# A change to a kernel

A Trainium2 kernel in Tile. Each change is traced through the code before it is run; then its result is given, and at the end why.

## The inputs

From the reference program:

~~~python
D_MODEL = 1024
BATCH = 1
SEQ = 512
DEPTH = 2
GRID_W = 64
CTX_LEN = 256
HEAD_DIM = 64
NA_HEADS = 8
NA_WIDTH = NA_HEADS * HEAD_DIM
WIN_R = 8
WIN_C = 16
GQA_Q_HEADS = 8
GQA_KV_HEADS = 2
GQA_GROUP = GQA_Q_HEADS // GQA_KV_HEADS
GQA_WIDTH = GQA_Q_HEADS * HEAD_DIM
GQA_KV_WIDTH = GQA_KV_HEADS * HEAD_DIM
Q_BLOCK = 128
ROPE_THETA = 10000.0
ROT_AXIS = HEAD_DIM // 2
EPS = 1e-6
SPLIT_SIZES = (NA_WIDTH, NA_WIDTH, GQA_KV_WIDTH, GQA_KV_WIDTH,
               NA_WIDTH, GQA_WIDTH, NA_WIDTH, GQA_WIDTH, D_MODEL, D_MODEL)
KV_COLS = 2 * NA_WIDTH + 2 * GQA_KV_WIDTH
IN_COLS = sum(SPLIT_SIZES)
kernel_name = "hybrid_na_gqa_prefix_dit"
_drawn_inputs = setup_inputs
def setup_inputs(seed: int = 0) -> dict:
    key = jax.random.key(seed)
    ks = jax.random.split(key, 16)
    f32 = jnp.float32
    nrm = lambda k, shape, s: jax.random.normal(k, shape, f32) * s
    return {
        "x": nrm(ks[0], (BATCH, SEQ, D_MODEL), 1.0),
        "c": nrm(ks[1], (BATCH, D_MODEL), 1.0),
        "ctx": nrm(ks[2], (BATCH, CTX_LEN, D_MODEL), 1.0),
        "c_ctx": nrm(ks[3], (D_MODEL,), 1.0),
        "w_ada": nrm(ks[4], (DEPTH, D_MODEL, 3 * D_MODEL), D_MODEL ** -0.5),
        "b_ada": nrm(ks[5], (DEPTH, 3 * D_MODEL), 0.02),
        "norm_g": 1.0 + nrm(ks[6], (DEPTH, D_MODEL), 0.05),
        "w_in": nrm(ks[7], (DEPTH, D_MODEL, IN_COLS), D_MODEL ** -0.5),
        "q_norm_a": 1.0 + nrm(ks[8], (DEPTH, HEAD_DIM), 0.05),
        "k_norm_a": 1.0 + nrm(ks[9], (DEPTH, HEAD_DIM), 0.05),
        "q_norm_b": 1.0 + nrm(ks[10], (DEPTH, HEAD_DIM), 0.05),
        "k_norm_b": 1.0 + nrm(ks[11], (DEPTH, HEAD_DIM), 0.05),
        "rpb": nrm(ks[12], (DEPTH, NA_HEADS, 2 * WIN_R - 1, 2 * WIN_C - 1), 0.1),
        "w_o_a": nrm(ks[13], (DEPTH, NA_WIDTH, D_MODEL), NA_WIDTH ** -0.5),
        "w_o_b": nrm(ks[14], (DEPTH, GQA_WIDTH, D_MODEL), GQA_WIDTH ** -0.5),
        "w_out": nrm(ks[15], (DEPTH, D_MODEL, D_MODEL), D_MODEL ** -0.5),
    }
def setup_inputs(seed=0):
    import zlib
    import numpy as np
    out = dict(_drawn_inputs(seed))
    spreads = {}
    factors = {'b_ada': 3.645,
     'norm_g': 3.98,
     'q_norm_a': 8.0,
     'k_norm_a': 8.0,
     'q_norm_b': 8.0,
     'k_norm_b': 8.0,
     'rpb': 8.0}
    for name, (base, spread) in spreads.items():
        noise = np.random.default_rng([zlib.crc32(name.encode()), seed]).standard_normal(out[name].shape)
        drawn = base * np.exp(spread * noise) if base else spread * noise
        out[name] = __import__('jax').numpy.asarray(drawn.astype(out[name].dtype))
    for name, factor in factors.items():
        out[name] = (out[name] * factor).astype(out[name].dtype)
    return out
~~~

## The kernel

This version passes the check below. Parts that the changes do not touch are left out, as marked.

~~~python
from contextlib import ExitStack
import concourse.bass as bass
import concourse.tile as tile
from concourse import mybir
from concourse._compat import with_exitstack
F32 = mybir.dt.float32
F32R = mybir.dt.float32r
AF = mybir.ActivationFunctionType
ALU = mybir.AluOpType
AX = mybir.AxisListType.X
DM = 1024
NLAT = 512
# ... lines 13 to 15 left out
GRID_W = 64
ROWS = 8
KT = DM // 128
# ... lines 19 to 25 stand in the diff
    return ap.bitcast(F32R)
# ... lines 27 to 34 stand in the diff
    cp = es.enter_context(tc.tile_pool(name="cp", bufs=1))
# ... lines 36 to 42 stand in the diff
        uid[0] += 1
# ... lines 44 to 64 stand in the diff
    xs1 = drp.tile([NLAT, DM], F32, name="xs1")
    def x_src(t):
# ... lines 67 to 94 stand in the diff
    G.memset(ones, 1.0)
    cth = stp.tile([16, 128], F32, name="cth")
    S.activation(cth, crow, AF.Tanh, scale=0.5)
    csl = stp.tile([16, 128], F32, name="csl")
# ... lines 99 to 115 stand in the diff
    def mod_finish(l, sums, k0, k1):
        for v in range(2):
            sh, sc = modc[:, l, v, k0:k1], modc[:, l, v, 8 + k0:8 + k1]
            V.tensor_tensor(sh, sums[:, 0, :, v], gcol[:, 16 * l + k0:16 * l + k1], ALU.add)
            V.tensor_tensor(sc, sums[:, 1, :, v], gcol[:, 16 * l + 8 + k0:16 * l + 8 + k1], ALU.add)
            V.tensor_scalar(sc, sc, 1.0, 32.0, ALU.add, ALU.mult)
            V.tensor_tensor(sc, sc, gcol[:, 32 + 8 * l + k0:32 + 8 * l + k1], ALU.mult)
    def ada_half(half, pool):
        row = pool.tile([4, 2, 512], F32, tag="row", name=nm("row"), bufs=1)
        for part in range(2):
            pt = psw()
            c0 = 1024 * part + 512 * half
            for k in range(KT):
                w = pool.tile([128, 512], F32, tag="rawx", name=nm("rawx"), bufs=8)
                nc.sync.dma_start(w, w_ada[0, 128 * k:128 * k + 128, c0:c0 + 512])
                hi = wp.tile([128, 512], F32R, tag="whi", name=nm("whi"))
                S.copy(hi, w)
                lo = wp.tile([128, 512], F32R, tag="wlo", name=nm("wlo"))
                (G if k % 3 == 2 else V).tensor_tensor(lo, w, F(hi), ALU.subtract)
# ... lines 135 to 141 stand in the diff
                            row[:, part, 128 * f:128 * f + 128], ident[0:4, 0:4])
        sums = pool.tile([128, 2, 4, 2], F32, tag="sums", name=nm("sums"))
        pv = pt.rearrange("p (a f v) -> p a f v", a=2, f=4)
        V.tensor_copy(sums, pv[:, :, :, 0:2])
        V.tensor_tensor(sums, sums, pv[:, :, :, 2:4], ALU.add)
        mod_finish(0, sums, 4 * half, 4 * half + 4)
    def ada_steps(l, col0, nv, pool, done):
        st = {}
        def step(k):
            if k == 0:
                st["a"] = [pool.tile([128, 512], F32, tag=f"acc{v}", name=nm("acc"), bufs=1) for v in range(nv)]
            w = pool.tile([128, 512], F32, tag="rawb", name=nm("rawb"), bufs=2)
            nc.sync.dma_start(w, w_ada[l, 128 * k:128 * k + 128, col0:col0 + 512])
            for v, a in enumerate(st["a"]):
                if k == 0:
                    V.tensor_scalar(a, w, scol[:, k, v:v + 1], None, ALU.mult)
                else:
                    V.scalar_tensor_tensor(a, w, scol[:, k, v:v + 1], a, ALU.mult, ALU.add)
            if k == KT - 1:
                done(st["a"])
        return [lambda k=k: step(k) for k in range(KT)]
    def ada_cols(l, pool):
        sums = cp.tile([128, 2, 8, 2], F32, name=nm("sums"), tag="sums")
# ... lines 165 to 171 stand in the diff
                                 ones[:, 0:1], start=True, stop=True)
                f0 = 4 * (ch % 2)
                V.tensor_copy(sums[:, ch // 2, f0:f0 + 4, :], pt.rearrange("p (f v) -> p f v", v=2))
                if ch == 3:
                    mod_finish(l, sums, 0, 8)
            res += ada_steps(l, 512 * ch, 2, pool, done)
        return res
    def ada_gate(l, pool, nv):
        gv = pool.tile([128, nv, DM], F32, tag="gate", name=nm("gate"), bufs=1)
        brow = pool.tile([128, DM], F32, tag="brow", name=nm("brow"), bufs=1)
        nc.sync.dma_start(brow, b_ada[l:l + 1, 2048:3072].to_broadcast([128, DM]))
        res = []
# ... lines 184 to 190 stand in the diff
                    V.tensor_scalar(g, g, 0.5, None, ALU.mult)
            res += ada_steps(l, 2048 + 512 * ch, nv, pool, done)
        return gv, res
    def rstd(ss, n, eps_n, w):
        a = sp.tile([128, 8], F32, tag="rsa", name=nm("rsa"))
        G.tensor_scalar(a[:, :w], ss, eps_n, None, ALU.add)
        b = sp.tile([128, 8], F32, tag="rsb", name=nm("rsb"))
        G.tensor_tensor(b[:, :w], a[:, :w], ehalf[:, :w], ALU.pow)
        return b[:, :w]
    def make_hx(l, t, xt, hx, pool):
        full = pool.tile([128, 8, 128], F32, tag="full", name=nm("full"), bufs=2)
# ... lines 202 to 213 stand in the diff
                kk = 4 * h + k
                S.activation(full[:, kk, :], pt[:, 128 * k:128 * k + 128], AF.Identity,
                             bias=modc[:, l, v, kk:kk + 1], scale=modc[:, l, v, 8 + kk:9 + kk])
            hi = hx[0][h].rearrange("p (k n) -> p k n", k=4)[:, :, 128 * t:128 * t + 128]
            lo = hx[1][h].rearrange("p (k n) -> p k n", k=4)[:, :, 128 * t:128 * t + 128]
# ... lines 219 to 233 stand in the diff
            (S.copy if h else V.tensor_copy)(d, pt.rearrange("p (k n) -> p k n", k=4))
    def start_mod(k, yT, hx):
        d = yT[k // 4].rearrange("p (k n) -> p k n", k=4)[:, k % 4, :]
        for v, (n0, n1) in enumerate(((0, 512), (512, 768))):
            V.tensor_scalar(d[:, n0:n1], d[:, n0:n1], modc[:, 0, v, 8 + k:9 + k], modc[:, 0, v, k:k + 1],
                            ALU.mult, ALU.add)
# ... lines 240 to 248 stand in the diff
            S.copy(hi[:, :n], raw[:, :n])
            lo = wp.tile([128, 512], F32R, tag="wlo", name=nm("wlo"))
            e = lo_eng(k)
            e.tensor_tensor(lo[:, :n], raw[:, :n], F(hi[:, :n]), ALU.subtract)
            res.append((hi, lo))
        return res
    pool_lo = lambda k: G
    mix_lo = lambda k: V if k % 2 == 1 else G
    def hx_k(hx, part, k):
        return hx[part][k // 4].rearrange("p (k n) -> p k n", k=4)[:, k % 4, :]
    def mm3(ps, lhs, rhs, first, last):
# ... lines 260 to 272 stand in the diff
        nk = len(w)
        for k in range(nk):
            hi, lo = a(0, k), a(1, k)
# ... lines 276 to 286 stand in the diff
        return rstd(ss[:, :nh], nh, HD * EPS, nh)
    def mul_heads(dst, ps, rs, nh):
        V.tensor_tensor(dst.rearrange("p (h d) -> p h d", d=64),
                        ps.rearrange("p (h d) -> p h d", d=64),
                        rs.unsqueeze(2).to_broadcast([128, nh, 64]), ALU.mult)
    def evac_na(dst):
        def f(t, ps):
            rs = head_rstd(ps, 8)
            mul_heads(dst[:, 512 * t:512 * t + 512], ps, rs, 8)
        return f
    def split_v(ps, hi, lo, hi_src=None):
        S.copy(R(hi), ps)
        V.tensor_tensor(R(lo), ps, hi, ALU.subtract)
    def evac_va(dsts):
        def f(t, ps):
            d = dsts[t // 3].rearrange("p (t n) -> p t n", t=3)[:, t % 3, :]
            d = d.rearrange("p (r q d) -> p r q d", q=4, d=64)
            s = ps.rearrange("p (r e d) -> p r e d", e=2, d=64)
            hi, lo = d[:, :, 0:4:3, :], d[:, :, 1:3, :]
            split_v(s, hi, lo)
# ... lines 307 to 332 stand in the diff
        grow = (gbc[:, 2 * l, :], gk8)
        with tc.tile_pool(name=f"rot{l}", bufs=1) as rp:
            cosn = rp.tile([128, 2, 4, 64], F32, name=nm("cosn"))
            nc.sync.dma_start(cosn, rope)
            for i in range(2):
# ... lines 338 to 353 stand in the diff
            tok_proj(w, 512, a_hx, t, evac_va(va))
            run(bg, per_bg)
        qa = big("qa")
        w = load_w(W, C_AQ, 512, KT, mix_lo)
        for t in range(qt):
            tok_proj(w, 512, a_hx, t, evac_na(qa))
# ... lines 360 to 366 stand in the diff
                st = {}
                def evac(f, n0, n1, ps):
                    d = dst.rearrange("p (f n) -> p f n", f=4)[:, f, n0:n1]
                    S.activation(d, ps, AF.Tanh, scale=0.5)
                    V.scalar_tensor_tensor(d, d, 1.0, ps, ALU.add, ALU.mult)
                def ld():
                    st["w"] = load_w(W, col0, 512, KT, pool_lo)
                res = [ld]
                for f in range(4):
                    for n0, n1 in spans:
                        res.append(lambda f=f, n0=n0, n1=n1: chan_proj(st["w"], f, a_hx, n0, n1, evac))
                return res
            def g_pieces(col0, dst):
                st = {}
# ... lines 381 to 383 left out
                def ld():
                    st["w"] = load_w(W, col0, 512, KT, pool_lo)
                res = [ld]
                for f in range(4):
# ... lines 388 to 399 stand in the diff
                    else:
                        T.transpose(pt[:, c0:c0 + 128], src, ident)
                hi = att["p"].tile([128, 512], F32R, tag="pth", name=nm("pth"))
                lo = att["p"].tile([128, 512], F32R, tag="ptl", name=nm("ptl"))
                S.copy(hi[:, n0:n1], pt[:, n0:n1])
                V.tensor_tensor(lo[:, n0:n1], pt[:, n0:n1], F(hi[:, n0:n1]), ALU.subtract)
                return hi, lo
# ... lines 407 to 413 stand in the diff
            def split_rows(src, hi, lo, g):
                if len(src.shape) == 3:
                    hi, lo = (a.rearrange("p (s n) -> p s n", n=64) for a in (hi, lo))
                if g is None:
                    S.copy(hi, src)
                    V.tensor_tensor(lo, src, F(hi), ALU.subtract)
                else:
                    S.activation(hi, src, AF.Copy, scale=g)
                    V.scalar_tensor_tensor(lo, src, g, F(hi), ALU.mult, ALU.subtract)
            def rows(a, half):
                return a[64 * half:64 * half + 64]
            def stage_k(ps, c0, c1, kh, kl, g):
# ... lines 426 to 429 left out
            def stage_q(ps, c0, c1, qs, g, half):
                for e in range(2):
                    gg = None if g is None else rows(g, e)
                    split_rows(rows(ps, e), rows(qs[e], half(e))[:, c0:c1], rows(qs[e], 1 - half(e))[:, c0:c1], gg)
            def k_tiles():
                kh = [att["p"].tile([128, 768], F32R, tag=f"kh{e}", name=nm("kh"), bufs=1) for e in range(2)]
                kl = [att["p"].tile([128, 768], F32R, tag=f"kl{e}", name=nm("kl"), bufs=1) for e in range(2)]
                for e in range(2):
                    V.tensor_scalar(rows(kl[e], 1 - e).rearrange("p (a b) -> p a b", b=128),
                                    rows(ones, 1 - e).unsqueeze(1).to_broadcast([64, 6, 128]),
                                    0.0, None, ALU.mult)
                return kh, kl
            def q_tiles():
                n = 768 if first else 512
# ... lines 444 to 450 stand in the diff
            def scores(ps, q, kh, kl, cuts):
                for c0, n, sl in cuts:
                    T.matmul(ps[:, c0:c0 + n], q, sl(kh), start=True, stop=False)
                    T.matmul(ps[:, c0:c0 + n], q, sl(kl), start=False, stop=True)
            def cut(a, b):
                return lambda k: k[:, a:b]
            def ctx_scores(q, kh, kl):
                pss = ps_score()
                for i in range(2):
                    scores(pss, q[:, 512 + 128 * i:640 + 128 * i], kh, kl,
                           [(256 * i, 256, cut(512, 768))])
                mx = sp.tile([128, 2], F32, tag="mx", name=nm("mx"), bufs=4)
                V.tensor_reduce(mx, pss.rearrange("p (i n) -> p i n", i=2), AX, ALU.max, negate=True)
                p = p_tile()
                r = sp.tile([128, 2], F32, tag="r", name=nm("r"), bufs=4)
                for i in range(2):
                    S.activation(p[:, 256 * i:256 * i + 256], pss[:, 256 * i:256 * i + 256], AF.Exp,
                                 bias=mx[:, i:i + 1], accum_out=r[:, i:i + 1])
                softmax_tail(p, 512, r, [(0, 256), (256, 512)])
                return p
            def ctx_values(p, vsl, dst, e):
# ... lines 472 to 478 stand in the diff
                head_out(po, e, dst)
# ... lines 480 to 494 stand in the diff
            bedg = att["p"].tile([128, 512], F32, tag="bedg", name=nm("bedg"), bufs=1)
            V.memset(bint[:, 256:512], 0.0)
# ... lines 497 to 499 left out
            def load_bias(h):
                nc.sync.dma_start(bint[:, 0:256], bias_int[l, h])
                for i in range(2):
                    nc.sync.dma_start(bedg[64 * i:64 * i + 64, 128 * i:128 * i + 128],
                                        bias_edge[l, h, 64 * i:64 * i + 64])
            def na_stage(j, kh, kl):
                qs = q_tiles()
                cs = slice(128 * j, 128 * j + 128)
# ... lines 508 to 521 stand in the diff
                return qs
            def na_scores(h, q, kh, kl):
                load_bias(h)
                ps_ = []
                for i in range(4):
                    pss = ps_score()
                    qi = q[:, 128 * i:128 * i + 128]
                    if i == 0:
                        scores(pss, qi, kh, kl, [(0, 128, cut(0, 128)), (128, 384, cut(384, 768))])
                    else:
                        o = 128 * (i - 1)
                        step = 512 - o
                        def sl(k, o=o, step=step):
                            a = k[:, o:o + 256]
                            return bass.AP(tensor=a.tensor, offset=a.offset,
                                           ap=[a.ap[0], [step, 2], [1, 256]])
                        for kk, b in ((kh, True), (kl, False)):
                            T.matmul(pss.rearrange("p (s n) -> p s n", s=2), qi, sl(kk), start=b, stop=not b)
                    p = p_tile()
                    mx = sp.tile([128, 2], F32, tag="mx", name=nm("mx"), bufs=4)
                    V.tensor_tensor_reduce(p[:, :512], pss, bedg if i == 0 else bint, -1.0, 3e38,
                                           ALU.add, ALU.min, mx[:, 0:1])
# ... lines 544 to 550 stand in the diff
                pe, p0, p1, p2 = ps_
                e = h % 2
# ... lines 553 to 559 stand in the diff
                        [(pe[:, c0:c0 + 128], None)]
                        + [(pp[:, c0:c0 + 128], 64 + 128 * i) for i, pp in enumerate((p0, p1, p2))])
                    T.matmul(po, vsl(4 + k), hi, start=k == 0, stop=False)
                    T.matmul(po, vsl(4 + k), lo, start=False, stop=False)
                hi, lo = transpose_split([(pe[:, 0:128], None), (p0[:, 0:128], 64), (p0[:, 128:256], 192),
                                          (p1[:, 0:128], 320)], 0, 448)
                for a in (hi, lo):
                    T.matmul(po[:, 0:192], vsl(0), a[:, 0:192], start=False, stop=False)
                    T.matmul(po[:, 64:320], vsl(1), a[:, 192:448], start=False, stop=False)
                hi, lo = transpose_split([(pe[:, 128:256], None), (p1[:, 128:256], 64), (p2[:, 0:128], 192),
# ... lines 570 to 576 left out
            def pipeline(fill, scores_of, values_of):
                per = -(-len(fill) // 8)
                prev = None
                for h in range(8):
                    st = scores_of(h)
# ... lines 582 to 589 left out
            def na_first(h):
# ... lines 591 to 595 left out
                return ps_, ctx_scores(q, akh[e], akl[e]) if first else None
            def values_of(dst, f):
                def g(h, st):
                    vsl = f(h, st[0])
                    if first:
                        e = h % 2
                        zv = dst.rearrange("p (f n) -> p f n", f=4)
                        ctx_values(st[1], vsl, zv[64 * e:64 * e + 64, h // 2, 512:768], e)
                return g
# ... lines 605 to 611 stand in the diff
                rs = head_rstd(ps[:, 0:128], 2)
                if t < 4:
# ... lines 614 to 618 left out
                S.copy(R(d[:, :, 0, :]), s)
                S.copy(R(d[:, :, 2, :]), s)
                V.tensor_tensor(R(d[:, :, 1, :]), s, d[:, :, 0, :], ALU.subtract)
            w = load_w(W, C_BKV, 256, KT, mix_lo)
            for t in range(6):
                tok_proj(w, 256, a_hx, t, evac_bkv)
            qb = big("qb")
            w = load_w(W, C_BQ, 512, KT, mix_lo)
            def evac_bq(t, ps):
# ... lines 628 to 631 left out
                else:
                    rope_heads(d, ps, rs, 8, gbc[:, 2 * l, :], None)
# ... lines 634 to 639 stand in the diff
            gkh, gkl = k_tiles()
            load_k(lambda t: kb[:, t, :], gkh, gkl, None)
            qv = qb.rearrange("p (t n) -> p t n", t=6)
            def gq_stage(j):
# ... lines 644 to 650 stand in the diff
                return qs
            def gq_scores(q, kh, kl):
                ps_ = []
                for i in range(4):
                    pss = ps_score(768)
                    scores(pss, q[:, 128 * i:128 * i + 128], kh, kl,
                           [(0, 512, cut(0, 512)), (512, 256, cut(512, 768))])
                    p = p_tile()
                    mx = sp.tile([128, 2], F32, tag="mx", name=nm("mx"), bufs=4)
# ... lines 660 to 673 stand in the diff
                    T.matmul(po, vsl(k), hi, start=k == 0, stop=False)
                    T.matmul(po, vsl(k), lo, start=False, stop=k == 5)
                zv = zb.rearrange("p (f n) -> p f n", f=4)
                head_out(po, e, zv[64 * e:64 * e + 64, h // 2, 0:512])
                return vsl
            def gq_first(h):
# ... lines 680 to 684 left out
                return ps_, ctx_scores(q, gkh[kv], gkl[kv]) if first else None
            run(fill, 1 + len(spans))
# ... lines 687 to 693 stand in the diff
            fill = g_pieces(C_GB, tgb[0]) + g_pieces(C_GA + 512, tga[1]) + g_pieces(C_GB + 512, tgb[1])
            per_bg = -(-len(bg) // len(fill))
            while fill:
                run(fill, 1)
                run(bg, per_bg)
            run(bg, len(bg))
            def hilo(src, name):
                hi, lo = big(name + "h"), big(name + "l")
                sv = src.rearrange("p (f n) -> p f n", f=4)
                hv = hi.rearrange("p (f n) -> p f n", f=4)
                lv = lo.rearrange("p (f n) -> p f n", f=4)
# ... lines 705 to 712 left out
            for half in range(2):
                ta = tga[half].rearrange("p (f n) -> p f n", f=4)
# ... lines 715 to 735 left out
            for t in range(nt):
                xt = xv[t // 3][:, t % 3, :]
# ... lines 738 to 740 left out
            for n in range(2):
                w = load_w(w_out[l], 512 * n, 512, KT, mix_lo)
                def evac_o(t, ps, n=n):
                    cs = slice(512 * n, 512 * n + 512)
                    t1 = mp.tile([128, 512], F32, tag="t1", name=nm("t1"), bufs=2)
                    V.tensor_tensor(t1, ps, gv[:, 0 if t < 4 else 1, cs], ALU.mult)
                    xt = xts[t]
                    V.tensor_tensor(xt[:, cs], xt[:, cs], t1, ALU.add)
                    if not first:
                        nc.sync.dma_start(o_lat[16 * t:16 * t + 16][:, :, cs], xt[:, cs])
# ... lines 751 to 786 stand in the diff
    inside = (du >= 0) & (du <= 15)
    ro = kr[None, :] - qr[:, None] + 7
    d['bias_int'] = np.where(inside, rpb[:, :, ro, np.where(inside, du, 0) + 7], np.float32(NEG))
    co = kc[None, :128] - qc[:, None] + 15
    co[64:] = kc[None, :128] - (qc[64:, None] - 8) + 7
    d['bias_edge'] = rpb[:, :, ro[:, :128], co]
    half = 16
    inv = (1.0 / (np.float32(10000.0) ** (np.arange(half, dtype=np.float32) / np.float32(half)))).astype(np.float32)
    tok = np.arange(NLAT)
    row, col = (tok % 8).astype(np.float32), (tok // 8).astype(np.float32)
# ... lines 797 to 806 left out
def kernel(**inputs):
# ... lines 808 to 815 left out
    for name in _INS:
        a = _np.ascontiguousarray(inputs[name])
        arrays[f"in_{name}_dram"] = a
        args.append(nc.dram_tensor(f"in_{name}_dram", a.shape, _mybir.dt.from_np(a.dtype), kind="ExternalInput").ap())
    for i, (shape, dtype) in enumerate(_OUTS):
        dt = _mybir.dt.from_np(_np.dtype(dtype))
        args.append(nc.dram_tensor(f"out_{i}_dram", shape, dt, kind="ExternalOutput").ap())
# ... lines 823 to 827 left out
~~~

## The check

Each version is built for the chip and then run in the instruction-level simulator with its race detector on. The run must end, and the outputs must be finite and agree with the reference within bounds. A version can fail by a data race, a semaphore race, a deadlock, NaN or inf, wrong values, a read of memory that it has not written, or a refusal by the build. The simulator fills memory that was never written with NaN and refuses most reads of bytes that still belong to an earlier tile. Tile gives a tile its slot at its first write; tiles of one tag take their slots in the order in which the code first writes them, while other ready work may be reordered; a deadlock over slots is found when the kernel is built.

## Change 1, to the kernel above

~~~diff
--- before.py
+++ after.py
@@ -19,7 +19,9 @@
 EPS = 1e-6
 NEG = -1.0e30
 NP_NA = 8
-NP_GQ = 8
+NP_GQ = 7
+NA_POOL = (1, 3)
+GQ_POOL = (3,)
 C_AK, C_AV, C_BKV, C_AQ, C_BQ, C_AZ, C_BZ, C_GA, C_GB = (
     0, 512, 1024, 1280, 1792, 2304, 2816, 3328, 4352)
 def R(ap):
@@ -27,8 +29,7 @@
 def F(ap):
     return ap.bitcast(F32)
 @with_exitstack
-def hybrid_kernel(es: ExitStack, tc, x, c, ctx, c_ctx, w_ada, b_ada, norm_g, w_in,
-                  q_norm_a, k_norm_a, q_norm_b, k_norm_b, w_o_a, w_o_b, w_out,
+def hybrid_kernel(es: ExitStack, tc, x, ctx, cvec, w_ada, b_ada, small, gvec, w_in, w_o_a, w_o_b, w_out,
                   bias_int, bias_edge, rope, ident_d, out):
     nc = tc.nc
     V, S, G, T = nc.vector, nc.scalar, nc.gpsimd, nc.tensor
@@ -36,7 +37,6 @@
     bigp = es.enter_context(tc.tile_pool(name="bigp", bufs=9))
     wp = es.enter_context(tc.tile_pool(name="wp", bufs=8))
     sp = es.enter_context(tc.tile_pool(name="sp", bufs=3))
-    ps_w = es.enter_context(tc.tile_pool(name="ps_w", bufs=3, space=bass.MemoryType.PSUM))
     drp = es.enter_context(tc.tile_pool(name="drp", bufs=1, space=bass.MemoryType.DRAM))
     uid = [0]
     def nm(s):
@@ -44,21 +44,18 @@
         return f"{s}_{uid[0]}"
     def big(name):
         return bigp.tile([128, 3072], F32, tag="big", name=nm(name))
-    px = [None, 0]
-    def open_px():
-        st = ExitStack()
-        px[0] = st.enter_context(tc.tile_pool(name=nm("px"), bufs=5, space=bass.MemoryType.PSUM))
-        def close():
-            st.close()
-            px[0] = None
-        return close
-    def psw(n=512):
-        px[1] += 1
-        if px[0] is not None and px[1] % 8 >= 3:
-            t = px[0].tile([128, 512], F32, tag="x", name=nm("psx"))
-        else:
-            t = ps_w.tile([128, 512], F32, tag="w", name=nm("psw"))
-        return t[:, :n]
+    pm = {}
+    es.callback(lambda: pm["es"].close())
+    def open_ps(**kinds):
+        if "es" in pm:
+            pm["es"].close()
+        pm["es"] = ExitStack()
+        for kind, (bufs, cols) in kinds.items():
+            pool = tc.tile_pool(name=nm("ps" + kind), bufs=bufs, space=bass.MemoryType.PSUM)
+            pm[kind] = (pm["es"].enter_context(pool), cols)
+    def psw(n=512, kind="w"):
+        pool, cols = pm[kind]
+        return pool.tile([128, cols], F32, tag=kind, name=nm("ps" + kind))[:, :n]
     x0, ctx0 = x[0], ctx[0]
     x_lat = x0.rearrange("(r c) d -> c r d", c=GRID_W)
     o_lat = out[0].rearrange("(r c) d -> c r d", c=GRID_W)
@@ -67,28 +64,25 @@
         if t < 4:
             return x_lat[16 * t:16 * t + 16]
         return ctx0[(t - 4) * 128:(t - 3) * 128, :]
-    close_px = open_px()
+    es_n = ExitStack()
+    open_ps(w=(6, 512), t=(2, 512))
     ident = cp.tile([128, 128], F32, name="ident")
     nc.sync.dma_start(ident, ident_d)
     st_es = ExitStack()
     stp = st_es.enter_context(tc.tile_pool(name="stp", bufs=1))
     crow = stp.tile([16, 128], F32, name="crow")
-    nc.sync.dma_start(crow[0:8], c[0].rearrange("(k p) -> k p", p=128))
-    nc.sync.dma_start(crow[8:16], c_ctx.rearrange("(k p) -> k p", p=128))
-    stg = stp.tile([56, 128], F32, name="stg")
-    for l in range(2):
-        nc.sync.dma_start(stg[16 * l:16 * l + 16], b_ada[l, 0:2048].rearrange("(k p) -> k p", p=128))
-        nc.sync.dma_start(stg[32 + 8 * l:40 + 8 * l], norm_g[l].rearrange("(k p) -> k p", p=128))
-        for i, gv in enumerate((q_norm_a, k_norm_a)):
-            r = 48 + 4 * l + 2 * i
-            nc.sync.dma_start(stg[r:r + 1, 0:64], gv[l:l + 1, :])
-            nc.sync.dma_start(stg[r:r + 1, 64:128], gv[l:l + 1, :])
-            nc.sync.dma_start(stg[r + 1:r + 2, 0:64], gv[l:l + 1, :])
-            nc.sync.dma_start(stg[r + 1:r + 2, 64:128], gv[l:l + 1, :])
+    nc.sync.dma_start(crow, cvec)
+    stg = stp.tile([52, 128], F32, name="stg")
+    nc.sync.dma_start(stg, small)
     gbc = cp.tile([128, 4, 64], F32, name="gbc")
-    for l in range(2):
-        for i, gv in enumerate((q_norm_b, k_norm_b)):
-            nc.sync.dma_start(gbc[:, 2 * l + i, :], gv[l:l + 1, :].to_broadcast([128, 64]))
+    hx0 = [[big("hx") for _ in range(2)] for _ in range(2)]
+    yT = [big("yT") for _ in range(2)]
+    xts0 = []
+    npool = es_n.enter_context(tc.tile_pool(name="nrm", bufs=2))
+    for t in range(6):
+        xt = npool.tile([128, DM], F32, tag="x", name=nm("x"), bufs=6)
+        nc.sync.dma_start(xt, x_src(t))
+        xts0.append(xt)
     ehalf = cp.tile([128, 8], F32, name="ehalf")
     G.memset(ehalf, -0.5)
     ones = cp.tile([128, 128], F32, name="ones")
@@ -99,17 +93,16 @@
     V.scalar_tensor_tensor(csl, cth, 1.0, crow, ALU.add, ALU.mult)
     V.tensor_scalar(csl, csl, 0.5, None, ALU.mult)
     scol = cp.tile([128, 8, 2], F32, name="scol")
-    pt = psw(16)
+    pt = psw(16, "t")
     T.transpose(pt, csl, ident[0:16, 0:16])
     V.tensor_copy(scol, pt.rearrange("p (v k) -> p k v", v=2))
     sc4 = cp.tile([128, 8, 4], F32R, name="sc4")
     V.tensor_copy(sc4[:, :, 0:2], scol)
     V.tensor_tensor(sc4[:, :, 2:4], scol, F(sc4[:, :, 0:2]), ALU.subtract)
-    gcol = cp.tile([128, 56], F32, name="gcol")
-    pt = psw(56)
-    T.transpose(pt, stg, ident[0:56, 0:56])
+    gcol = cp.tile([128, 52], F32, name="gcol")
+    pt = psw(52, "t")
+    T.transpose(pt, stg, ident[0:52, 0:52])
     V.tensor_copy(gcol, pt)
-    st_es.close()
     modc = cp.tile([128, 2, 2, 16], F32, name="modc")
     def raw_tile():
         return wp.tile([128, 512], F32, tag="raw", name=nm("raw"), bufs=3)
@@ -135,7 +128,7 @@
                 T.matmul(pt[0:4], sc4[:, k, :], hi, start=k == 0, stop=False)
                 T.matmul(pt[0:4], sc4[:, k, :], lo, start=False, stop=k == KT - 1)
             S.copy(row[:, part, :], pt[0:4])
-        pt = psw(32)
+        pt = psw(32, "t")
         for part in range(2):
             for f in range(4):
                 T.transpose(pt[:, 16 * part + 4 * f:16 * part + 4 * f + 4],
@@ -165,7 +158,7 @@
         res = []
         for ch in range(4):
             def done(accs, ch=ch):
-                pt = psw(8)
+                pt = psw(8, "t")
                 for v in range(2):
                     for f in range(4):
                         T.matmul(pt[:, 2 * f + v:2 * f + v + 1], accs[v][:, 128 * f:128 * f + 128],
@@ -184,7 +177,7 @@
         for ch in range(2):
             def done(accs, ch=ch):
                 for v in range(nv):
-                    pt = psw()
+                    pt = psw(512, "t")
                     T.matmul(pt, ones, accs[v], start=True, stop=True)
                     g = gv[:, v, 512 * ch:512 * ch + 512]
                     V.tensor_tensor(g, pt, brow[:, 512 * ch:512 * ch + 512], ALU.add)
@@ -202,12 +195,12 @@
         ss = sp.tile([128, 1], F32, tag="ss1", name=nm("ss1"))
         S.activation(full.rearrange("p a b -> p (a b)"), xt, AF.Square, accum_out=ss)
         rs = rstd(ss, 1, DM * EPS, 1)
-        y = xt
+        y = pool.tile([128, DM], F32, tag="y", name=nm("y"), bufs=1)
         V.tensor_scalar(y, xt, rs, None, ALU.mult)
         v = 0 if t < 4 else 1
         full = pool.tile([128, 8, 128], F32, tag="full", name=nm("full"), bufs=2)
         for h in range(2):
-            pt = psw()
+            pt = psw(512, "t")
             for k in range(4):
                 T.transpose(pt[:, 128 * k:128 * k + 128], y[:, 512 * h + 128 * k:512 * h + 128 * k + 128], ident)
             for k in range(4):
@@ -219,15 +212,14 @@
             V.tensor_copy(R(hi), full[:, 4 * h:4 * h + 4, :])
             V.tensor_tensor(R(lo), full[:, 4 * h:4 * h + 4, :], hi, ALU.subtract)
     def start_y(t, pool, yT):
-        xt = pool.tile([128, DM], F32, tag="x", name=nm("x"), bufs=6)
-        nc.sync.dma_start(xt, x_src(t))
+        xt = xts0[t]
         junk = pool.tile([128, DM], F32, tag="junk", name=nm("junk"), bufs=1)
         ss = sp.tile([128, 1], F32, tag="ss1", name=nm("ss1"))
         S.activation(junk, xt, AF.Square, accum_out=ss)
         rs = rstd(ss, 1, DM * EPS, 1)
         V.tensor_scalar(xt, xt, rs, None, ALU.mult)
         for h in range(2):
-            pt = psw()
+            pt = psw(512, "t")
             for k in range(4):
                 T.transpose(pt[:, 128 * k:128 * k + 128], xt[:, 512 * h + 128 * k:512 * h + 128 * k + 128], ident)
             d = yT[h].rearrange("p (k n) -> p k n", k=4)[:, :, 128 * t:128 * t + 128]
@@ -240,9 +232,9 @@
         hi, lo = hx_k(hx, 0, k), hx_k(hx, 1, k)
         S.copy(R(hi), d)
         (G if k % 3 == 2 else V).tensor_tensor(R(lo), d, hi, ALU.subtract)
-    def load_w(src, col0, n, nk, lo_eng):
+    def load_w(src, col0, n, nk, lo_eng, k0=0):
         res = []
-        for k in range(nk):
+        for k in range(k0, k0 + nk):
             raw = raw_tile()
             nc.sync.dma_start(raw[:, :n], src[128 * k:128 * k + 128, col0:col0 + n])
             hi = wp.tile([128, 512], F32R, tag="whi", name=nm("whi"))
@@ -260,13 +252,14 @@
         T.matmul(ps, lhs[0], rhs[0], start=first, stop=False)
         T.matmul(ps, lhs[0], rhs[1], start=False, stop=False)
         T.matmul(ps, lhs[1], rhs[0], start=False, stop=last)
+    def tok_mm(ps, w, n, a, t, k0, k1):
+        for k in range(k0, k1):
+            hi, lo = a(0, k), a(1, k)
+            mm3(ps, (R(hi[:, 128 * t:128 * t + 128]), R(lo[:, 128 * t:128 * t + 128])),
+                (w[k][0][:, :n], w[k][1][:, :n]), k == 0, k == KT - 1)
     def tok_proj(w, n, a, t, evac):
         ps = psw(n)
-        nk = len(w)
-        for k in range(nk):
-            hi, lo = a(0, k), a(1, k)
-            mm3(ps, (R(hi[:, 128 * t:128 * t + 128]), R(lo[:, 128 * t:128 * t + 128])),
-                (w[k][0][:, :n], w[k][1][:, :n]), k == 0, k == nk - 1)
+        tok_mm(ps, w, n, a, t, 0, KT)
         evac(t, ps)
     def chan_proj(w, f, a, n0, n1, evac):
         ps = psw(n1 - n0)
@@ -276,11 +269,12 @@
             mm3(ps, (w[k][0][:, 128 * f:128 * f + 128], w[k][1][:, 128 * f:128 * f + 128]),
                 (R(hi[:, n0:n1]), R(lo[:, n0:n1])), k == 0, k == nk - 1)
         evac(f, n0, n1, ps)
+    hp = {}
     def run(fill, n):
         for _ in range(min(n, len(fill))):
             fill.pop(0)()
     def head_rstd(ps, nh):
-        sq = sp.tile([128, 512], F32, tag="sq", name=nm("sq"), bufs=2)
+        sq = hp["p"].tile([128, 512], F32, tag="sq", name=nm("sq"), bufs=2)
         S.activation(sq[:, :64 * nh], ps, AF.Square)
         ss = sp.tile([128, 8], F32, tag="ss8", name=nm("ss8"))
         V.tensor_reduce(ss[:, :nh], sq[:, :64 * nh].rearrange("p (h d) -> p h d", d=64), AX, ALU.add)
@@ -307,26 +301,50 @@
         return f
     def rope_heads(dst, ps, rs, nh, ta, tb):
         n = 64 * nh
-        y = sp.tile([128, 512], F32, tag="sq", name=nm("ry"), bufs=2)
+        y = hp["p"].tile([128, 512], F32, tag="ry", name=nm("ry"), bufs=3)
         mul_heads(y[:, :n], ps, rs, nh)
         yv = y[:, :n].rearrange("p (h d) -> p h d", d=64)
         dv = dst.rearrange("p (h d) -> p h d", d=64)
-        G.tensor_tensor(dv, yv, ta.unsqueeze(1).to_broadcast([128, nh, 64]), ALU.mult)
+        V.tensor_tensor(dv, yv, ta.unsqueeze(1).to_broadcast([128, nh, 64]), ALU.mult)
         if tb is not None:
             G.tensor_tensor(yv, yv, tb.unsqueeze(1).to_broadcast([128, nh, 64]), ALU.mult)
             dg = dst.rearrange("p (g s j) -> p g s j", s=2, j=16)
             yg = y[:, :n].rearrange("p (g s j) -> p g s j", s=2, j=16)
             G.tensor_tensor(dg, dg, yg[:, :, ::-1, :], ALU.add)
-    def layer(l, hx, nxt):
+    def layer(l, hx, nxt, mid):
         first = l == 0
         ntok = NTOK if first else NLAT
         qt = 6 if first else 4
         a_hx = lambda part, k: hx_k(hx, part, k)
         spans = [(0, 512), (512, 768)] if first else [(0, 512)]
         W = w_in[l]
-        gq = gcol[:, 48 + 4 * l:49 + 4 * l]
+        gq = gcol[:, 48 + 2 * l:49 + 2 * l]
         gk = cp.tile([128, 1], F32, name=nm("gk"))
-        V.tensor_scalar(gk, gcol[:, 50 + 4 * l:51 + 4 * l], 8.0, None, ALU.mult)
+        V.tensor_scalar(gk, gcol[:, 49 + 2 * l:50 + 2 * l], 8.0, None, ALU.mult)
+        bgp_es = ExitStack()
+        ka = big("ka")
+        if first:
+            w = load_w(W, C_AK, 512, 4, mix_lo)
+            pss = []
+            for t in range(5):
+                pss.append(psw())
+                tok_mm(pss[t], w, 512, a_hx, t, 0, 4)
+            mid()
+            w += load_w(W, C_AK, 512, 4, mix_lo, 4)
+            hp["p"] = bgp_es.enter_context(tc.tile_pool(name=f"cp{l}", bufs=1))
+            ev = evac_na(ka)
+            for t in range(5):
+                tok_mm(pss[t], w, 512, a_hx, t, 4, 8)
+                ev(t, pss[t])
+            tok_proj(w, 512, a_hx, 5, ev)
+            bg = ada_cols(1, hp["p"])
+        else:
+            hp["p"] = bgp_es.enter_context(tc.tile_pool(name=f"cp{l}", bufs=1))
+            w = load_w(W, C_AK, 512, KT, mix_lo)
+            for t in range(6):
+                tok_proj(w, 512, a_hx, t, evac_na(ka))
+            bg = []
+        per_bg = -(-len(bg) // (6 + qt))
         tabs = cp.tile([128, 2, 2, 4, 64], F32, name="tabs", tag="tabs")
         gk8 = cp.tile([128, 64], F32, name="gk8", tag="gk8")
         G.tensor_scalar(gk8, gbc[:, 2 * l + 1, :], 8.0, None, ALU.mult)
@@ -338,16 +356,6 @@
                 for j in range(2):
                     G.tensor_tensor(tabs[:, i, j], cosn[:, j],
                                     grow[i].unsqueeze(1).to_broadcast([128, 4, 64]), ALU.mult)
-        bgp_es = ExitStack()
-        bg = []
-        if first:
-            bg = ada_cols(1, bgp_es.enter_context(tc.tile_pool(name="bgp", bufs=1)))
-        per_bg = -(-len(bg) // (12 + qt))
-        ka = big("ka")
-        w = load_w(W, C_AK, 512, KT, mix_lo)
-        for t in range(6):
-            tok_proj(w, 512, a_hx, t, evac_na(ka))
-            run(bg, per_bg)
         va = [big("va0"), big("va1")]
         w = load_w(W, C_AV, 512, KT, mix_lo)
         for t in range(6):
@@ -360,7 +368,6 @@
             run(bg, per_bg)
         run(bg, len(bg))
         bgp_es.close()
-        px_close[0]()
         att = {}
         if True:
             def z_pieces(col0, dst):
@@ -388,12 +395,17 @@
                     for n0, n1 in spans:
                         res.append(lambda f=f, n0=n0, n1=n1: chan_proj(st["w"], f, a_hx, n0, n1, evac))
                 return res
-            def softmax_tail(p, n, r, pieces):
+            def softmax_tail(p, n, r, pieces, eng=None):
                 V.reciprocal(r, r)
                 for i, (c0, c1) in enumerate(pieces):
-                    V.tensor_scalar(p[:, c0:c1], p[:, c0:c1], r[:, i:i + 1], 0.5, ALU.mult, ALU.mult)
+                    if eng is None:
+                        V.tensor_scalar(p[:, c0:c1], p[:, c0:c1], r[:, i:i + 1], 0.5, ALU.mult, ALU.mult)
+                    else:
+                        G.tensor_scalar(r[:, i:i + 1], r[:, i:i + 1], 0.5, None, ALU.mult)
+                        G.tensor_tensor(p[:, c0:c1], p[:, c0:c1],
+                                        r[:, i:i + 1].to_broadcast([128, c1 - c0]), ALU.mult)
             def transpose_split(blocks, n0=0, n1=512):
-                pt = psw()
+                pt = psw(512, "t")
                 for src, c0 in blocks:
                     if c0 is None:
                         T.transpose(pt.rearrange("p (s n) -> p s n", n=64)[:, 0:8:7, :], src, ident)
@@ -407,7 +419,7 @@
             def head_out(po, e, dst):
                 n = dst.shape[-1]
                 m, o = 64 * e, 64 * (1 - e)
-                t1 = sp.tile([128, 512], F32, tag="sq", name=nm("ho"), bufs=2)
+                t1 = att["p"].tile([128, 512], F32, tag="ho", name=nm("ho"), bufs=1)
                 S.copy(t1[m:m + 64, :n], po[o:o + 64, :n])
                 V.tensor_tensor(t1[m:m + 64, :n], po[m:m + 64, :n], t1[m:m + 64, :n], ALU.add)
                 G.tensor_tensor(dst, dst, t1[m:m + 64, :n], ALU.mult)
@@ -444,7 +456,7 @@
                 return [att["p"].tile([128, n], F32R, tag=f"qs{e}", name=nm("qs"), bufs=1) for e in range(2)]
             def load_k(src, kh, kl, g):
                 for t0, t1 in ((0, 4), (4, 6)):
-                    pt = psw(128 * (t1 - t0))
+                    pt = psw(128 * (t1 - t0), "t")
                     for t in range(t0, t1):
                         T.transpose(pt[:, 128 * (t - t0):128 * (t - t0) + 128], src(t), ident)
                     stage_k(pt, 128 * t0, 128 * t1, kh, kl, g)
@@ -472,7 +484,7 @@
                 hi, lo = transpose_split(
                     [(p[:, 256 * i + 128 * k:256 * i + 128 * k + 128], 256 * k + 128 * i)
                      for k in range(2) for i in range(2)])
-                po = psw(256)
+                po = psw(256, "v")
                 for k in range(2):
                     T.matmul(po, vsl(4 + k), hi[:, 256 * k:256 * k + 256], start=k == 0, stop=False)
                     T.matmul(po, vsl(4 + k), lo[:, 256 * k:256 * k + 256], start=False, stop=k == 1)
@@ -480,15 +492,14 @@
             def p_tile():
                 return att["p"].tile([128, att["w"]], F32, tag="p", name=nm("p"), bufs=att["np"])
             def ps_score(n=512):
-                return att["ps"].tile([128, max(512, att["psw"])], F32, tag="s", name=nm("pss"))[:, :n]
-            def open_att(name, width, n_p, n_s, w_s):
+                return psw(n, "s")
+            def open_att(name, width, n_p):
                 st = ExitStack()
                 att["p"] = st.enter_context(tc.tile_pool(name=name, bufs=2))
-                att["ps"] = st.enter_context(tc.tile_pool(name=name + "s", bufs=n_s, space=bass.MemoryType.PSUM))
-                att["pv"] = st.enter_context(tc.tile_pool(name=name + "v", bufs=1, space=bass.MemoryType.PSUM))
-                att["w"], att["np"], att["psw"] = width, n_p, w_s
+                att["w"], att["np"] = width, n_p
                 return st
-            na_es = open_att(f"na{l}", 512, NP_NA, 4, 512)
+            open_ps(w=(2, 512), t=(2, 512), s=(3, 512), v=(1, 512))
+            na_es = open_att(f"na{l}", 512, NP_NA)
             za = big("za")
             fill = z_pieces(C_AZ, za)
             bint = att["p"].tile([128, 512], F32, tag="bint", name=nm("bint"), bufs=1)
@@ -508,14 +519,14 @@
                 kv = ka.rearrange("p (t n) -> p t n", t=6)
                 qv = qa.rearrange("p (t n) -> p t n", t=6)
                 load_k(lambda t: kv[:, t, cs], kh, kl, gk)
-                pt = psw()
+                pt = psw(512, "t")
                 for t in range(4):
                     T.transpose(pt[:, 128 * t:128 * t + 128], qv[:, t, cs], ident)
                 stage_q(pt[:, 64:448], 128, 512, qs, gq, lambda e: e)
                 ends = pt.rearrange("p (s n) -> p s n", n=64)[:, 0:8:7, :]
                 stage_q(ends, 0, 128, qs, gq, lambda e: e)
                 if first:
-                    pt = psw(256)
+                    pt = psw(256, "t")
                     for t in range(2):
                         T.transpose(pt[:, 128 * t:128 * t + 128], qv[:, 4 + t, cs], ident)
                     stage_q(pt, 512, 768, qs, gq, lambda e: e)
@@ -544,7 +555,7 @@
                     r = sp.tile([128, 2], F32, tag="r", name=nm("r"), bufs=4)
                     S.activation(p[:, :512], p[:, :512], AF.Exp, bias=mx[:, 0:1], scale=-1.0,
                                  accum_out=r[:, 0:1])
-                    softmax_tail(p, 512, r[:, 0:1], [(0, 512)])
+                    softmax_tail(p, 512, r[:, 0:1], [(0, 512)], G if i in NA_POOL else None)
                     ps_.append(p)
                 return ps_
             def na_values(h, ps_):
@@ -553,7 +564,7 @@
                 def vsl(t):
                     d = va[t // 3].rearrange("p (t n) -> p t n", t=3)[:, t % 3, :]
                     return R(d[:, 128 * h:128 * h + 128])
-                po = att["pv"].tile([128, 512], F32, tag="v", name=nm("pv"))
+                po = psw(512, "v")
                 for k in range(2):
                     c0 = 256 + 128 * k
                     hi, lo = transpose_split(
@@ -605,7 +616,9 @@
             run(fill, 1 + len(spans))
             pipeline(fill, na_first, values_of(za, na_values))
             na_es.close()
-            gq_es = open_att(f"gq{l}", 768, NP_GQ, 2, 1024)
+            open_ps(w=(5, 512), t=(3, 512))
+            bp_es = ExitStack()
+            hp["p"] = bp_es.enter_context(tc.tile_pool(name=f"bp{l}", bufs=2))
             vb = big("vb")[:, 0:2304].rearrange("p (t h n) -> p t h n", t=6, h=2)
             kb = big("kb")[:, 0:768].rearrange("p (t n) -> p t n", t=6)
             def evac_bkv(t, ps):
@@ -634,6 +647,9 @@
             for t in range(qt):
                 tok_proj(w, 512, a_hx, t, evac_bq)
             zb = big("zb")
+            bp_es.close()
+            gq_es = open_att(f"gq{l}", 768, NP_GQ)
+            open_ps(w=(1, 512), t=(2, 512), s=(2, 1024), v=(1, 512))
             tga = [big("tga0"), None]
             tgb = [None, None]
             fill = z_pieces(C_BZ, zb) + g_pieces(C_GA, tga[0])
@@ -644,7 +660,7 @@
                 qs = q_tiles()
                 cs = slice(128 * j, 128 * j + 128)
                 for t0, t1 in ((0, 4), (4, 6)) if first else ((0, 4),):
-                    pt = psw(128 * (t1 - t0))
+                    pt = psw(128 * (t1 - t0), "t")
                     for t in range(t0, t1):
                         T.transpose(pt[:, 128 * (t - t0):128 * (t - t0) + 128], qv[:, t, cs], ident)
                     stage_q(pt, 128 * t0, 128 * t1, qs, None, lambda e: j // 2)
@@ -660,14 +676,14 @@
                     V.tensor_reduce(mx[:, 0:1], pss, AX, ALU.max, negate=True)
                     r = sp.tile([128, 2], F32, tag="r", name=nm("r"), bufs=4)
                     S.activation(p, pss, AF.Exp, bias=mx[:, 0:1], accum_out=r[:, 0:1])
-                    softmax_tail(p, 768, r[:, 0:1], [(0, 768)])
+                    softmax_tail(p, 768, r[:, 0:1], [(0, 768)], G if i in GQ_POOL else None)
                     ps_.append(p)
                 return ps_
             def gq_values(h, ps_):
                 e, kv = h % 2, h // 4
                 def vsl(t):
                     return R(vb[:, t, kv, 64 * e:64 * e + 128])
-                po = att["pv"].tile([128, 512], F32, tag="v", name=nm("pv"))
+                po = psw(512, "v")
                 for k in range(6):
                     hi, lo = transpose_split([(pp[:, 128 * k:128 * k + 128], 128 * i)
                                               for i, pp in enumerate(ps_)])
@@ -687,7 +703,7 @@
             pipeline(fill, gq_first, values_of(zb, gq_values))
             gq_es.close()
         with tc.tile_pool(name=f"mrg{l}", bufs=1) as mp:
-            px_close[0] = open_px()
+            open_ps(w=(6, 512), t=(2, 512))
             extra = lambda name: mp.tile([128, 3072], F32, tag="extra", name=nm(name))
             gv, bg = ada_gate(l, mp, 2 if first else 1)
             tgb[0], tga[1], tgb[1] = big("tgb0"), big("tga1"), extra("tgb1")
@@ -751,36 +767,42 @@
                     elif n == 1:
                         if t < 4:
                             nc.sync.dma_start(xs1[128 * t:128 * t + 128, :], xt)
-                        make_hx(1, t, xt, nxt(), mp)
+                        late.append(lambda: make_hx(1, t, xt, nxt(), mp))
+                late = []
                 for t in range(nt):
                     tok_proj(w, 512, a_m, t, evac_o)
-            if not first:
-                px_close[0]()
-    hx0 = [[big("hx") for _ in range(2)] for _ in range(2)]
-    yT = [big("yT") for _ in range(2)]
-    with tc.tile_pool(name="nrm", bufs=2) as npool:
-        for t in range(6):
-            start_y(t, npool, yT)
-        for half in range(2):
-            ada_half(half, npool)
-            for k in range(4):
-                start_mod(4 * half + k, yT, hx0)
-    px_close = [close_px]
+                    run(late, len(late) - 1)
+                run(late, len(late))
+    for t in range(6):
+        start_y(t, npool, yT)
+    ada_half(0, npool)
+    for k in range(4):
+        start_mod(k, yT, hx0)
+    def second_half():
+        ada_half(1, npool)
+        nc.sync.dma_start(gbc, gvec.to_broadcast([128, 256]))
+        for k in range(4, 8):
+            start_mod(k, yT, hx0)
+        es_n.close()
+        st_es.close()
     hx1 = []
     def nxt():
         if not hx1:
             hx1.extend([[big("hx") for _ in range(2)] for _ in range(2)])
         return hx1
-    layer(0, hx0, nxt)
-    layer(1, hx1, None)
-_INS = ['x', 'c', 'ctx', 'c_ctx', 'w_ada', 'b_ada', 'norm_g', 'w_in', 'q_norm_a', 'k_norm_a',
-        'q_norm_b', 'k_norm_b', 'w_o_a', 'w_o_b', 'w_out', 'bias_int', 'bias_edge',
-        'rope', 'ident']
+    layer(0, hx0, nxt, second_half)
+    layer(1, hx1, None, None)
+_INS = ['x', 'ctx', 'cvec', 'w_ada', 'b_ada', 'small', 'gvec', 'w_in', 'w_o_a', 'w_o_b', 'w_out',
+        'bias_int', 'bias_edge', 'rope', 'ident']
 _OUTS = [((1, 512, 1024), 'float32')]
 def _layout(inputs):
     import numpy as np
     d = {k: np.asarray(v) for k, v in inputs.items()}
     rpb = d.pop('rpb')
+    d['cvec'] = np.concatenate([d['c'].reshape(8, 128), d['c_ctx'].reshape(8, 128)])
+    norms = [np.concatenate([d[n][l], d[n][l]])[None] for l in range(2) for n in ('q_norm_a', 'k_norm_a')]
+    d['small'] = np.concatenate([d['b_ada'][:, :2048].reshape(32, 128), d['norm_g'].reshape(16, 128)] + norms)
+    d['gvec'] = np.concatenate([d[n][l] for l in range(2) for n in ('q_norm_b', 'k_norm_b')])[None]
     qc, qr = np.arange(128) // 8, np.arange(128) % 8
     kc, kr = np.arange(256) // 8, np.arange(256) % 8
     du = kc[None, :] - qc[:, None]
~~~

### Trace

1. Diff in order.
- `NP_GQ` 8 to 7; `NA_POOL`, `GQ_POOL` added.
- Signature and `_INS`: `cvec`, `small`, `gvec` replace five inputs.
- `ps_w`, `px` replaced by `open_ps`/`psw(n, kind)`.
- `crow`, `stg` [52,128], `gbc` loads packed; `hx0`, `yT`, `xts0` moved up; `nrm` and `stp` live longer.
- `gcol` 52 columns; transposes take kind `t`.
- `make_hx`: new tag `y`.
- `load_w` gets `k0`; `tok_mm` split out; `sq`, `ry`, `ho` move to pools.
- `rope_heads`: one multiply moves to V.
- `layer`: first projection split around `mid()`.
- `softmax_tail`: G variant.
- Attention PSUM pools and `bp` pool.
- `make_hx` calls deferred through `late`; `second_half`; `_layout`.

2. Do the packed inputs land under the old indices? `small` is 32 rows of `b_ada` (row 16l+k), 16 of `norm_g` (32+8l+k), then norms in the order (0,q),(0,k),(1,q),(1,k), rows 48 to 51. `mod_finish` reads `16*l`, `16*l+8`, `32+8*l`; the gains read `48+2*l` and `49+2*l`. The halves of each norm row repeat the 64 values, as the old four DMAs did. `cvec` rows 0-7 hold `c`, 8-15 hold `c_ctx`. `gvec` has four 64-blocks in the order `2*l+i`. `_INS` and the signature agree name by name.

3. `nc.sync.dma_start(gbc, gvec.to_broadcast([128, 256]))` has a [128,4,64] destination and a [128,256] source. Could the builder object to the ranks? `dma_start(xt, x_src(t))` already pairs [128,1024] with [16,8,1024], and both sides here have 32768 elements, 256 contiguous per partition. The first read of `gbc` is in `gk8`, traced after `mid()`, so the write precedes it.

4. PSUM banks. Start and merge: 6+2=8. NA: 2+2+3+1=8. Projection: 5+3=8. GQ: 1+2+2×2+1=8, since 1024 fp32 is two banks. Each `open_ps` closes the old stack first; fill closures look up `pm[kind]` when called. Stale `s` and `v` keys after a switch are used only inside attention, which reopens them. `scores` for 768 columns cuts at 512, a bank edge, as the Trainium skill's PSUM page demands of one matmul.

5. First projection of layer 0. Five `psw()` tiles take five of six `w` slots; k=0..3 accumulate, with `k == 0` alone starting. `mid()` calls `ada_half(1)`, which takes the sixth slot for part 0, copies it out, then part 1. Then k=4..7 resume, stopping at `KT - 1`, and t=5 takes a slot. Can the interleaved groups clear each other's bits? The Trainium skill (PSUM) says `first_mm` clears a whole bank on its quadrants; each group has its own bank here, so no.

6. Weights across `mid()`: `w[0..3]` are read again by `tok_proj(w, 512, a_hx, 5, ev)`, so four of eight `whi`/`wlo` slots stay held. `ada_half(1)` writes 16 tiles of each tag through the rest. Does a fixed rotation bring the fifth back to a held slot? The slots come from a free pool: the nine `big` slots already serve `hx` tiles that stay live while `za` and `vb` are taken, beyond nine writes, which fixed rotation could not do. Four free slots drain as each matmul pair ends; afterwards `load_w(..., 4, mix_lo, 4)` fills exactly eight. No cycle.

7. Data before `mid()`: `ada_half(0)` sets `modc` 0..3, `start_mod(0..3)` writes `hx0[.][0]`; `tok_mm` 0..4 reads `k // 4 == 0` only. The second half writes `hx0[.][1]` before k=4..7 read it. `ev` needs `hp["p"]`, which is set after `mid()` and before its first call. `es_n` closes before `st_es`, the reverse of opening, and `cp0` opens after both.

8. Start-up space, per partition. bigp 9×12288=110592; wp 16×2048+3×2048=38912; nrm 24576+4096+4096+16384+128=49280; stp 4×512=2048; cp 7296 with 32-byte padding; sp about 640. Sum 208768, within about 212,800. The old peak had no stp but 4096 of `sq`, thus more. Merge: `y` adds 4096, `sq` in sp frees 4096, net zero. GQ: `p` loses 3072, `ho` adds 2048, sp loses 4096. NA: +2048−4096.

9. Seven `p` slots. In layer 0 a head writes five tiles. While head h−1 holds five, head h gets two, and its third waits for `gq_values(h-1)`. Do those values need anything that head h holds? They need `t`, `v`, `pth`, `ptl`, `ho`; scores hold `p`, `s`, `mx`, `r`. Earlier in `t` order stands `gq_stage` of head h, whose `qs` (bufs=1) needs the scores of h−1 finished; these needed only the values of h−2. Induction runs from h=0 (five of seven) through a middle head to h=7. The ctx tile is freed by `ctx_values`, also with nothing held. The body of `pipeline` is partly left out; eight slots were already below ten.

10. G softmax: `r` and `p` are SBUF tiles, legal for that engine; `r*0.5` then `p*r` equals the old product. The `[128,1]` broadcast reads the same partition it writes, so each Q7 core stays on its own partitions. Tile orders V's reciprocal, G's pair and the transposes.

11. `late`: the lambda binds `t` and `xt` as locals of that `evac_o` call, so each entry keeps its own. With n=0, `run(late, -1)` loops zero times. With n=1, t=0 keeps one; t=1 runs the first; t=5 leaves one, run by the last line. `y` receives the scaled copy, so `xt` stays intact for its `xs1` DMA. `hx1` slots are asked for later than before, which only loosens the demand.

12. `ada_cols` gives 32 steps, `per_bg` ceil(32/12)=3; 12 trips cover it, and `run(bg, len(bg))` clears any rest before `bgp_es.close()`. Its `hp["p"]` holds `sq`, `ry`, `acc`, `rawb`, 18432 bytes, where 49280 were just freed.

13. `bp` opens after `na_es.close()` and closes before `open_att` for GQ; `head_rstd` and `rope_heads` run only in between. `head_out` uses `att["p"]`, open then.

14. Forecast: no fault followed from any step. The riskiest new access is the re-read of `w[0..3]` at t=5 after `mid()` cycles the same tags; the four spare slots, and lifetimes tracked to `tok_proj(w, 512, a_hx, 5, ev)`, close it. Next is the seventh `p` slot, closed in step 9. The version should pass.

Verdict before the run: it passes the check (chance of passing: 85 in 100).

### Result

The version passed the check.

## Why change 1 passed

A near version deadlocked:

~~~text
DeadlockException: Deadlock detected!
Tile gk8_7850 (needed by I-7851, InstTensorScalarPtr from kernel.py::350) is waiting for a slot of tag 'gk8' (without tag= or offset=, a tile's tag is its name) of pool 'cp' (bufs=1); all of that tag's slots are held by gk8_849.
Tile raw_187_699 (needed by I-700, InstDMACopy from kernel.py::239) is waiting for a slot of tag 'raw' of pool 'wp' (bufs=3); all of that tag's slots are held by raw_178_681, raw_181_687, raw_184_693.
[cut]
~~~

From that version to this one:

~~~diff
--- before.py
+++ after.py
@@ -66,5 +66,5 @@
         return ctx0[(t - 4) * 128:(t - 3) * 128, :]
     es_n = ExitStack()
-    open_ps(w=(5, 512), t=(3, 512))
+    open_ps(w=(6, 512), t=(2, 512))
     ident = cp.tile([128, 128], F32, name="ident")
     nc.sync.dma_start(ident, ident_d)
@@ -704,5 +704,5 @@
             gq_es.close()
         with tc.tile_pool(name=f"mrg{l}", bufs=1) as mp:
-            open_ps(w=(5, 512), t=(3, 512))
+            open_ps(w=(6, 512), t=(2, 512))
             extra = lambda name: mp.tile([128, 3072], F32, tag="extra", name=nm(name))
             gv, bg = ada_gate(l, mp, 2 if first else 1)
~~~

The easiest place to break was the first projection of layer 0. `pss.append(psw())` opens five `w` tiles, and `mid()` runs before their k=4..7 matmuls. Inside it `ada_half(1)` asks for a further `w` tile with `pt = psw()`. The finishing matmuls need `hx0[.][1]`, which `start_mod` writes only from that half's modulation. `open_ps(w=(6, 512), t=(2, 512))` leaves a sixth slot; part 0 releases it after `S.copy(row[:, part, :], pt[0:4])`, and part 1 reuses it.

The near version has `w=(5, 512)` there: all five slots wait for data that needs a sixth tile. The printed message does not name that PSUM pair. Counting `nm` calls makes `raw_178`, `raw_181`, `raw_184` and `raw_187` the four raw tiles of `load_w(W, C_AK, 512, 4, mix_lo, 4)`. They likely stall because the blocked `ada_half(1)` keeps `whi`/`wlo` slots, and the `gk8` wait likely follows from the stalled layer 0. The merge's `open_ps` also differs, but its `tok_proj` tiles close one by one; that line alone was not run.

The deciding rule, a tile keeps its slot until its last use, comes from the code together with the message.

On a chip. No chip run of this version is shown, and a pass in the simulator leaves that open.

The trace in hindsight. Step 5 decided it: five of six `w` slots held, the sixth serving both parts of `ada_half(1)`; step 6 closed the weight slots beside it. The recount agrees on start-up 208768 bytes, eight banks in each phase, and 32 background steps at 3 over 12 trips.

Step 13 is false in "`head_rstd` and `rope_heads` run only in between": `evac_na` calls `head_rstd` for `ka` and `qa` under the `cp{l}` pool, which is open then, so nothing fails. Step 12 is false in counting `ry` in that pool: only `rope_heads` makes `ry`, and it runs under `bp{l}`, so `cp0` holds `sq`, `acc` and `rawb`, 12288 bytes and not 18432, which fits all the more. Step 1 is false in "five inputs": `c`, `c_ctx`, `norm_g` and the four q/k norm gains are seven, and nothing rests on that count. Step 9 rested partly on the left-out body of `pipeline`; the pass settles that seven `p` slots suffice, and also the `gbc` DMA shapes of step 3 in the build.

To carry over. When accumulations are left open across a call, count the PSUM slots they hold plus those the call needs from the same tag, and check whether their finish depends on the call's result.
